# A change to a kernel

A Trainium2 kernel in Tile. Each change is traced through the code before it is run; then its result is given, and at the end why.

## The inputs

From the reference program:

~~~python
D_MODEL = 1024
BATCH = 1
SEQ = 512
DEPTH = 1
ATTN_HEADS = 8
ATTN_HEAD_DIM = 64
ATTN_WIDTH = ATTN_HEADS * ATTN_HEAD_DIM
KV_LATENT = 128
IDX_HEADS = 8
IDX_HEAD_DIM = 64
TOPK_MAX = 256
Q_BLOCK = 128
POOL_WINDOWS = (2, 4, 8, 16)
POOL_GROUP = 128
POOL_WIDTH = len(POOL_WINDOWS) * POOL_GROUP
N_EXPERTS = 32
TOP_K_EXPERTS = 4
D_FF = 1024
SWIGLU_LIMIT = 7.0
SWIGLU_ALPHA = 1.702
MOE_BLOCK = 128
DEEPNORM_ALPHA = (2.0 * DEPTH) ** 0.25
DEEPNORM_BETA = (8.0 * DEPTH) ** -0.25
LN_EPS = 1e-5
N_MOD = 6
IN_SIZES = (ATTN_WIDTH, KV_LATENT, IDX_HEADS * IDX_HEAD_DIM, IDX_HEAD_DIM, IDX_HEADS, POOL_WIDTH, 2 * D_MODEL)
IN_COLS = sum(IN_SIZES)
kernel_name = 'hybrid_dsa_pool_moe_deepnorm_block'
_drawn_inputs = setup_inputs
def setup_inputs(seed: int = 0) -> dict:
    key = jax.random.key(seed)
    ks = jax.random.split(key, 24)
    f32 = jnp.float32
    L, D, E, F, R = DEPTH, D_MODEL, N_EXPERTS, D_FF, KV_LATENT
    nrm = lambda k, shape, s: jax.random.normal(k, shape, f32) * s
    return {
        'x': nrm(ks[0], (BATCH, SEQ, D), 1.0),
        'c': nrm(ks[1], (BATCH, D), 1.0),
        'w_ada': nrm(ks[2], (L, D, N_MOD * D), 0.5 * D ** -0.5),
        'b_ada': nrm(ks[3], (L, N_MOD * D), 0.01),
        'w_in': nrm(ks[4], (L, D, IN_COLS), D ** -0.5),
        'kv_norm_g': 1.0 + nrm(ks[5], (L, R), 0.02),
        'w_uk': nrm(ks[6], (L, R, ATTN_HEADS, ATTN_HEAD_DIM), R ** -0.5),
        'w_uv': nrm(ks[7], (L, R, ATTN_HEADS, ATTN_HEAD_DIM), R ** -0.5),
        'w_pool_group': nrm(ks[8], (L, len(POOL_WINDOWS), POOL_GROUP, POOL_GROUP), POOL_GROUP ** -0.5),
        'pool_scale': 1.0 + nrm(ks[9], (L, POOL_WIDTH), 0.02),
        'w_branch_attn': nrm(ks[10], (L, ATTN_WIDTH, D), ATTN_WIDTH ** -0.5),
        'w_branch_pool': nrm(ks[11], (L, POOL_WIDTH, D), POOL_WIDTH ** -0.5),
        'w_out': nrm(ks[12], (L, D, D), D ** -0.5 * DEEPNORM_BETA),
        'ln1_g': 1.0 + nrm(ks[13], (L, D), 0.02),
        'ln1_b': nrm(ks[14], (L, D), 0.02),
        'w_router': nrm(ks[15], (L, D, E), D ** -0.5),
        'b_router': nrm(ks[16], (L, E), 0.01),
        'w_gate_up': nrm(ks[17], (L, E, D, 2 * F), D ** -0.5),
        'b_gate_up': nrm(ks[18], (L, E, 2 * F), 0.01),
        'w_down': nrm(ks[19], (L, E, F, D), F ** -0.5 * DEEPNORM_BETA),
        'b_down': nrm(ks[20], (L, E, D), 0.01),
        'ln2_g': 1.0 + nrm(ks[21], (L, D), 0.02),
        'ln2_b': nrm(ks[22], (L, D), 0.02),
    }
def setup_inputs(seed=0):
    import zlib
    import numpy as np
    out = dict(_drawn_inputs(seed))
    spreads = {}
    factors = {'b_ada': 5.966,
     'kv_norm_g': 34.57,
     'pool_scale': 119.619,
     'b_router': 22.889,
     'b_gate_up': 55.741,
     'b_down': 39.512,
     'ln2_g': 21.023,
     'ln2_b': 21.408}
    for name, (base, spread) in spreads.items():
        noise = np.random.default_rng([zlib.crc32(name.encode()), seed]).standard_normal(out[name].shape)
        drawn = base * np.exp(spread * noise) if base else spread * noise
        out[name] = __import__('jax').numpy.asarray(drawn.astype(out[name].dtype))
    for name, factor in factors.items():
        out[name] = (out[name] * factor).astype(out[name].dtype)
    return out
~~~

## The kernel

This version passes the check below. Parts that the changes do not touch are left out, as marked.

~~~python
from contextlib import ExitStack
import concourse.bass as bass
import concourse.tile as tile
from concourse import mybir
from concourse.masks import make_identity
from concourse._compat import with_exitstack
import concourse._compat as _compat
def _quiet(msg, *args, **kwargs):
    pass
_compat.warn_once_per_call_stack = _quiet
_compat.log.warn_once_per_call_stack = _quiet
bass.log.warn_once_per_call_stack = _quiet
F32 = mybir.dt.float32
FR = mybir.dt.float32r
BF = mybir.dt.bfloat16
I32 = mybir.dt.int32
AF = mybir.ActivationFunctionType
OP = mybir.AluOpType
AX = mybir.AxisListType
P = 128
S = 512
D = 1024
KD = D // P
NT = S // P
H = 8
HD = 64
R = 128
E = 32
# ... lines 29 to 31 left out
ALPHA = 2.0 ** 0.25
EPS = 1e-5
NEG = -3.0e38
TAKEN = -3.3e38
BIG = 1.0e30
LIMIT = 7.0
# ... lines 38 to 44 stand in the diff
RANKED = tuple(range(FIRST)) + TRIPLE + WIDE[FIRST:] + NARROW
@with_exitstack
def tile_hybrid_block(ctx, tc, x, c, w_ada, b_ada, w_in, kv_norm_g, w_uk, w_uv, w_pool_group,
                      pool_scale, w_branch_attn, w_branch_pool, w_out, ln1_g, ln1_b, w_router,
                      b_router, w_gate_up, b_gate_up, w_down, b_down, ln2_g, ln2_b, out):
    nc = tc.nc
# ... lines 51 to 54 left out
    consts = ctx.enter_context(tc.tile_pool(name="consts", bufs=1))
    stream = ctx.enter_context(tc.tile_pool(name="stream", bufs=1))
    dram = ctx.enter_context(tc.tile_pool(name="dram", bufs=1, space=bass.MemoryType.DRAM))
    keep = ctx.enter_context(tc.tile_pool(name="keep", bufs=1))
    front = ExitStack()
    ft = front.enter_context(tc.tile_pool(name="front", bufs=1))
    ctx.enter_context(tc.manual_schedule())
    def bank(tag, shape=None, dt=F32):
        bufs = {"a": 4, "b": 2, "c": 2}[tag]
        return psum.tile(shape or [P, 512], dt, name="ps_" + tag, tag=tag, bufs=bufs)
# ... lines 65 to 71 stand in the diff
    class Feed:
        def __init__(self):
            self.queue, self.tiles, self.inflight, self.marks, self.limit = [], {}, 0, set(), RAW - 1
        def add(self, key, load, ring=True, after=None):
            self.queue.append((key, load, ring, after))
        def pump(self):
            while self.queue:
                key, load, ring, after = self.queue[0]
                if (ring and self.inflight >= self.limit) or (after is not None and after not in self.marks):
                    return
                self.queue.pop(0)
                self.tiles[key] = load()
                self.inflight += ring
        def done(self):
            self.inflight -= 1
            self.pump()
        def mark(self, name):
            self.marks.add(name)
            self.pump()
    class Weights:
        def __init__(self, at):
            self.at = at
        def gate_up(self, rows):
            def load(w, k):
                nc.sync.dma_start(w, self.matrix(w_gate_up)[k * P:(k + 1) * P, :])
            return [lambda w, k=k: load(w, k) for k in rows]
# ... lines 98 to 100 left out
        def down(self):
            def load(w, q):
                nc.sync.dma_start(w.rearrange("p (a n) -> p a n", a=2), self.matrix(w_down)[
                    q * 2 * P:(q + 1) * 2 * P, :].rearrange("(a p) n -> p a n", p=P))
            return [lambda w, q=q: load(w, q) for q in range(KD // 2)]
    moe = {}
    def expert_of(j):
        if j < FIRST:
# ... lines 109 to 111 left out
            if not box:
                box.append(nc.values_load(moe["perm_i"][0:1, j:j + 1], engines=[mybir.EngineType.SP],
                                          min_val=0, max_val=E - 1))
            return box[0]
        return at
# ... lines 117 to 123 stand in the diff
            late = ("D", j)
        return order + [late]
    def sources_of(order):
        w = [Weights(expert_of(j)) for j in range(E)]
# ... lines 128 to 145 stand in the diff
            chunk["done"] = True
            while self.held and self.held[0]["done"]:
                self.held.pop(0)
                self.load(1)
        def unsplit(self):
            return [c for c in self.queue[:AHEAD + 1] if not c["whole"] and "lo" not in c]
# ... lines 152 to 158 stand in the diff
                return
# ... lines 160 to 166 stand in the diff
                self.release(c)
        def next(self, ahead=AHEAD):
            if self.spent is not None:
                self.release(self.spent)
                self.spent = None
            while self.parts < ahead + 1 and self.unsplit():
                self.fetch()
            c = self.queue.pop(0)
            if not c["whole"]:
                self.parts -= 1
# ... lines 177 to 190 stand in the diff
    warm = slot([P, 1], "warm")
    nc.scalar.activation(warm, ones, AF.Sigmoid)
    cp = slot([12, P], "cp")
    nc.scalar.dma_start(cp[0:8], c.rearrange("b (k p) -> (b k) p", p=P))
    nc.scalar.dma_start(cp[8:12], pool_scale.rearrange("b (k p) -> (b k) p", p=P))
    bada = slot([12, 512], "bada")
    nc.scalar.dma_start(bada, b_ada.rearrange("b (n q) -> (b n) q", q=512))
    def loader(shape, *parts, tile_of=raw_tile, eng=nc.sync):
        def load():
            w = tile_of(shape)
            for view, src in parts:
                eng.dma_start(view(w), src)
            return w
        return load
    whole = lambda w: w
# ... lines 206 to 212 left out
    def add_ada1(o):
        for q in range(4):
            feed.add(("ada1", o, q), loader([P, 2, 2, 512], *[
                (lambda w, i=i: w[:, :, i], w_ada_v[:, 2 * q:2 * q + 2, i, o, :]) for i in range(2)]))
    x_two = [kept([P, 2, D], f"x_{o}") for o in range(2)]
    x_t = [x_two[t // 2][:, t % 2] for t in range(NT)]
    def load_x():
        for t in range(NT):
            nc.sync.dma_start(x_t[t], x2[t * P:(t + 1) * P, :])
    ADA_SLOTS = ("C3", "D1", "B2", "B3")
    def add_ada(g):
        for j in range(4):
            ada_feed.add(("ada2", g, j), loader([P, 2048], (whole, ada_src(1 + g // 2, 4 * (g % 2) + j)),
# ... lines 226 to 230 left out
    def add_cols(key, col, width=256):
        feed.add(key, loader([P, KD, width], (whole, w_in_v[:, :, col:col + width])))
    add_ada1(0)
    feed.add("x", load_x, ring=False)
# ... lines 235 to 237 left out
    feed.add("ada2", lambda: ada_feed.mark(("ada2", -1)), ring=False)
# ... lines 239 to 241 left out
    def small_loads(*rows):
        def load():
            for name, shape, tag, src in rows:
                small[name] = slot(shape, tag, name=name)
                nc.sync.dma_start(small[name], src)
        return load
    feed.add("small", small_loads(("kvg", [P, R], "kvg", kv_norm_g.to_broadcast([P, R])),
# ... lines 249 to 255 left out
    for g in range(4):
        add_cols(("g", 4 + g), G0 + (4 + g) * 256)
        if g == 1:
            feed.add("late", small_loads(("wuv", [P, 512], "wpg", w_uv[0].rearrange("r h d -> r (h d)")),
                                         ("wrt", [P, KD, E], "condp", w_router[0].rearrange("(k p) e -> p k e", p=P)),
                                         ("brt", [P, E], "brt", b_router.to_broadcast([P, E]))),
                     ring=False, after="pooled")
        if g % 2 == 0:
            feed.add(("bp", g // 2), loader([P, 4, 512], (whole, wbp[:, :, g * 256:g * 256 + 512])))
    for g in range(4):
        add_cols(("g", g), G0 + g * 256)
    for g in range(2):
        feed.add(("ba", g), loader([P, 4, 512], (whole, wba[:, :, g * 512:(g + 1) * 512])))
    for g in range(4):
        feed.add(("wo", g), loader([P, KD, 256], (whole, wo[:, :, g * 256:(g + 1) * 256])))
    feed.limit = RAW
    feed.pump()
    feed.limit = RAW - 1
    ident = consts.tile([P, P], F32, name="ident")
    make_identity(nc, ident)
    dist = slot([P, S], "dist")
    nc.gpsimd.iota(dist, pattern=[[1, S]], base=-(S - P), channel_multiplier=-1,
# ... lines 278 to 285 left out
    negm = slot([P, P], "negm")
    nc.vector.tensor_scalar(negm, dist[:, S - P:], 0.0, NEG, op0=OP.is_gt, op1=OP.mult)
    before = slot([P, P], "before", BF)
    nc.vector.tensor_scalar(before, dist[:, S - P:], 0.0, None, op0=OP.is_gt)
# ... lines 290 to 298 left out
    slots = consts.tile([P, P], BF, name="slots")
    nc.vector.tensor_scalar(slots, dist[:, S - P:], row, 1.0, op0=OP.add, op1=OP.add)
# ... lines 301 to 308 left out
    for r, j in enumerate(RANKED):
        nc.gpsimd.memset(order_row[:, j:j + 1], float(r))
    aux = kept([P, NT, E, 6], "aux", BF)
# ... lines 312 to 315 left out
    nc.vector.tensor_scalar(spare, row, float(S), None, op0=OP.add)
    exps = consts.tile([P, E], F32, name="exps")
    nc.gpsimd.iota(exps, pattern=[[1, E]], base=0, channel_multiplier=0, allow_small_or_imprecise_dtypes=True)
    pick_e = consts.tile([P, E], FR, name="pick_e")
    with nc.allow_low_precision("ones and zeros"):
        nc.vector.tensor_reduce(pick_e, ident.rearrange("p (i e) -> p e i", e=E), axis=AX.X, op=OP.add)
# ... lines 322 to 328 left out
    nc.vector.tensor_scalar(fixed, row32, float(FIRST), float(S * E * 2), op0=OP.is_lt, op1=OP.mult)
    pick8 = consts.tile([72, 8], F32, name="pick8")
    nc.vector.tensor_reduce(pick8, ident[0:72, 0:72].rearrange("p (i b) -> p b i", b=8), axis=AX.X, op=OP.add)
    acc_rows = dram.tile([S + P, D], F32, name="acc_rows")
    mod_parts = dram.tile([8, 8, 512], F32, name="mod_parts")
    h2_rows = dram.tile([S, D], F32, name="h2_rows")
    ps = bank("c")
# ... lines 336 to 351 left out
    xT = slot([P, 4, S], "B1", name="xT")
# ... lines 353 to 372 left out
        ps = bank("b", [P, 2, 4])
# ... lines 374 to 380 left out
        ps = bank("c")
# ... lines 382 to 391 left out
    def split(raw, view, width, eng=nc.vector):
        pair = ft.tile([P, 2, KD, width], FR, name="wp", tag="wp", bufs=3)
# ... lines 394 to 398 left out
    units = [("ki", split_ki, whole, HD + H, True)]
# ... lines 400 to 419 left out
    def one_pair():
        key, f, view, width, last = units.pop(0)
        raw = feed.tiles[key]
        if width == 256:
            v = view(raw)
            pair = ft.tile([P, 2, 4, 256], FR, name="wp", tag="wp", bufs=3)
            nc.scalar.activation(pair[:, 0], v, AF.Copy)
            nc.vector.tensor_sub(pair[:, 1], v, pair[:, 0].bitcast(F32))
        else:
            pair = f(raw, view(raw) if view else None, width)
# ... lines 430 to 445 left out
        ps = bank("a")
# ... lines 447 to 451 left out
    turned = [turn_x(k) for k in range(2)]
# ... lines 453 to 477 left out
        ps = [bank(tag) for tag in ("a", "a", "c", "c")]
# ... lines 479 to 495 left out
        ps = [bank("b") for _ in range(2)]
# ... lines 497 to 531 left out
    kiT = slot([P, S], "kiT")
# ... lines 533 to 550 left out
    ps = bank("b", [P, NT, H])
# ... lines 552 to 556 left out
        ps = bank("c", [P, NT, R])
# ... lines 558 to 591 left out
    def pool_window(g, ps):
# ... lines 593 to 599 left out
        pooled = slot([P, S], "pooled")
# ... lines 601 to 616 left out
        ps = proj()
# ... lines 618 to 626 left out
    def branch(w, i, v):
        ps = bank("a")
        cs = slice(i * P, (i + 1) * P)
# ... lines 630 to 669 left out
    def logits(u):
        b, g = units_at[u]
        n = (b + 1) * P
        lg = slot([P, 4, S], f"B{u % 2}", name="lg")
        mx = slot([P, 4], "mx", bufs=2)
        sm = slot([P, 4], "sm", bufs=2)
        for i in range(4):
            h = 4 * g + i
            ps = bank("a")
            nc.tensor.matmul(ps[:, 0:n], ql[h % 2][:, h // 2, :], ckvT[:, 0:n], start=True, stop=True)
            nc.vector.scalar_tensor_tensor(lg[:, i, 0:n], dsel[b], 2.0 ** -(h + 1), ps[:, 0:n],
                                           op0=OP.mult, op1=OP.add)
# ... lines 682 to 689 left out
    def weights(u):
        b, g = units_at[u]
        n = (b + 1) * P
        lg, _, sm = state[u]
# ... lines 694 to 696 left out
    def outputs(u):
        b, g = units_at[u]
        lg = state[u][0]
        o_ps = bank("b")
        def turn(s):
            ps = bank("c")
            for i in range(4):
                nc.tensor.transpose(ps[:, i * P:(i + 1) * P], lg[:, i, s * P:(s + 1) * P], ident)
            (nc.vector.tensor_copy if s % 2 else nc.scalar.copy)(pT[:, s % 2], ps)
# ... lines 706 to 710 left out
        nc.scalar.copy(oT[:, u % 2], o_ps)
    def values(u):
        b, g = units_at[u]
        ps = bank("b", [P, 2, P])
# ... lines 715 to 718 left out
        nc.scalar.copy(ya_raw[:, 2 * g:2 * g + 2, b * P:(b + 1) * P], ps)
# ... lines 720 to 723 left out
    def mod_row(rows, r):
        ps = bank("c")
# ... lines 726 to 749 left out
    ya = [slot([P, 4, S], f"B{i}", FR, name="ya") for i in range(2)]
# ... lines 751 to 757 left out
    g1 = [slot([P, 512], tag, name="gate1") for tag in ("u", "ckvT")]
# ... lines 759 to 765 left out
    def residual(t):
        for o in range(2):
            v = x_t[t][:, o * 512:(o + 1) * 512]
            nc.gpsimd.tensor_mul(v, v, a1[o])
            nc.gpsimd.tensor_add(v, v, b1[o])
        nc.gpsimd.dma_start(acc_rows[t * P:(t + 1) * P, :], x_t[t])
    def fill_rows(r):
        cs = slice((r % 2) * 512, (r % 2 + 1) * 512)
        ps = mod_row(prows, r)
        if r < 2:
            nc.scalar.copy(g1[r], ps)
        elif r < 4:
            nc.vector.tensor_add(b2[:, cs], b2[:, cs], ps)
        else:
            nc.vector.scalar_tensor_tensor(a2[:, cs], ps, 1.0, a2[:, cs], op0=OP.add, op1=OP.mult)
            nc.vector.scalar_tensor_tensor(b2[:, cs], ps, 1.0, b2[:, cs], op0=OP.add, op1=OP.mult)
    def wo_pair(g):
        tags = (("C0", "C1"), ("C3", "B2"), ("D1", "B3"), ("B0", "B1"))[g]
        hi, lo = (slot([P, KD, 256], tag, FR, name="wo") for tag in tags)
        raw = feed.tiles["wo", g]
        nc.scalar.activation(hi, raw, AF.Copy)
        nc.vector.tensor_sub(lo, raw, hi.bitcast(F32))
        feed.done()
        return hi, lo
    mix = [slot([P, 4, S], f"A{i}", FR, name="mix") for i in range(4)]
    def mixed(n, part):
        return mix[2 * part + n // 4][:, n % 4, :]
    def mix_parts(n, m):
        nc.scalar.activation(mixed(n, 0), m, AF.Copy)
        nc.vector.tensor_sub(mixed(n, 1), m, mixed(n, 0).bitcast(F32))
    wop, prev = [], None
    for n in range(KD):
        if n % 2 == 0:
            w = next_pair()
        ps = branch(w, n % 2, ya)
        m = slot([P, S], ("pooled", "kiT")[n % 2], name="m")
        nc.vector.tensor_mul(m, ps, ga[n // 4][:, n % 4, :])
        nc.gpsimd.tensor_add(m, m, yb[n // 4][:, n % 4, :])
        if prev:
            mix_parts(*prev)
        prev = n, m
        if n == 1:
            wop.append(wo_pair(0))
        if n == 5:
            wop.append(wo_pair(1))
        if n >= 2:
            fill_rows((0, 1, 4, 5, 2, 3)[n - 2])
    mix_parts(*prev)
    for g in (2, 3):
        wop.append(wo_pair(g))
# ... lines 816 to 822 stand in the diff
    def spread_of(st):
        mv = kept([P, 2], "ln_mv", bufs=2)
        rs = kept([P, 2], "ln_rs", bufs=2)
        nc.vector.bn_aggr(mv, st)
        nc.scalar.activation(rs[:, 0:1], mv[:, 1:2], AF.Sqrt, bias=eps)
# ... lines 828 to 832 left out
    def aggregate(st, n, v):
        rs = scales(st)
        nc.scalar.activation(n, v, AF.Identity, scale=rs[:, 0:1], bias=rs[:, 1:2])
    mask = kept([P, NT, E], "mask")
    gate = kept([P, NT, E], "gate")
# ... lines 838 to 840 left out
    mask_b = kept([P, NT, E], "mask_b", BF)
    def route(t, h2):
        hT = slot([P, KD, P], "wp", bufs=3, name="h2T")
        box = []
        def turn():
            for i in range(2):
                ps = bank("c")
                for k in range(4):
                    nc.tensor.transpose(ps[:, k * P:(k + 1) * P], h2[:, (4 * i + k) * P:(4 * i + k + 1) * P], ident)
                nc.scalar.copy(hT[:, 4 * i:4 * i + 4, :].rearrange("p k t -> p (k t)"), ps)
        def product():
            box.append(bank("b", [P, E]))
            for k in range(KD):
                nc.tensor.matmul(box[0], hT[:, k, :], small["wrt"][:, k, :], start=(k == 0), stop=(k == KD - 1))
        def choose():
            rl = gate[:, t, :]
            nc.vector.tensor_add(rl, box[0], small["brt"])
            nc.vector.max(top[:, t, :], rl)
            nc.vector.tensor_copy(pick[:, t, 0:4], top[:, t, 0:4])
            nc.vector.match_replace(mask[:, t, :], pick[:, t, :], rl, TAKEN)
            nc.vector.tensor_scalar(mask[:, t, :], mask[:, t, :], TAKEN, None, op0=OP.is_equal)
# ... lines 862 to 900 stand in the diff
    pos_ps = bank("c", [P, NT, E])
    for t in range(NT):
        nc.tensor.matmul(pos_ps[:, t, :], before, mask_b[:, t, :], start=True, stop=(t == 0))
        for u in range(t):
            nc.tensor.matmul(pos_ps[:, t, :], ones_b, mask_b[:, u, :], start=False, stop=(u == t - 1))
    pos1 = kept([P, NT, E], "pos1")
    nc.vector.scalar_tensor_tensor(pos1, pos_ps, 1.0, mask, op0=OP.add, op1=OP.mult)
    front.close()
    mp = ctx.enter_context(tc.tile_pool(name="moe", bufs=1))
    def mt(shape, tag, dt=F32, bufs=1, name=None):
        return mp.tile(shape, dt, name=name or tag, tag=tag, bufs=bufs)
    def slots_of(col, oh=None, narrow=False):
        oh = mt([P, NT, P], "oh", BF, bufs=NB) if oh is None else oh
        for t in range(NT):
            if narrow:
                nc.vector.tensor_scalar(oh[:, t, :].rearrange("p (i s) -> p i s", i=2), slots[:, 0:P // 2].rearrange(
                    "p (o s) -> p o s", o=1).to_broadcast([P, 2, P // 2]), col[:, t:t + 1], None, op0=OP.is_equal)
            else:
                nc.vector.tensor_scalar(oh[:, t, :], slots, col[:, t:t + 1], None, op0=OP.is_equal)
# ... lines 920 to 923 left out
    def rows_of(v, kind="", narrow=()):
        n = v.shape[1]
        rd = mt([P, NB], "sl_rd" + kind, I32, bufs=1 if kind else 3)[:, 0:n]
        nc.vector.scalar_tensor_tensor(rd, v[:, :, 0], float(P), v[:, :, 1], op0=OP.mult, op1=OP.add)
        un = mt([P, NB], "sl_un", bufs=2)[:, 0:n]
        nc.vector.tensor_scalar(un, v[:, :, 2], 1.0, spare, op0=OP.subtract, op1=OP.mult)
        wr = mt([P, NB], "sl_wr" + kind, I32, bufs=1 if kind else 3)[:, 0:n]
        nc.vector.tensor_sub(wr, rd, un)
        for lo, hi in runs_of(narrow):
            for v in (rd[:, lo:hi], wr[:, lo:hi]):
                nc.vector.tensor_scalar(v, v, 2.0, second_half, op0=OP.mult, op1=OP.add)
        return rd, wr
    def runs_of(flags):
        at = [i for i in range(len(flags) + 1) if (i > 0 and flags[i - 1]) != (i < len(flags) and flags[i])]
        return list(zip(at[::2], at[1::2]))
    def gates_of(v, kind=""):
        gt = mt([P, NB], "sl_gt" + kind, bufs=1 if kind else 3)[:, 0:v.shape[1]]
# ... lines 941 to 943 left out
    def units_of(j):
        return [(j, b) for b in range(1 + (j in TRIPLE))]
    def is_narrow(unit):
        return unit[0] in NARROW or unit[1] > 0
    units = [u for j in range(E) for u in units_of(j)]
    lists, ones_of = {}, {}
    def batch(keys, col_of, aux_of, kind="", narrow=()):
        n, ohs = len(keys), []
        narrow = list(narrow) or [False] * n
        for i, key in enumerate(keys):
            ones_of[key] = lambda i=i: ohs[i]
        def finish():
            ps = bank("c", [P, n, 6])
# ... lines 957 to 960 left out
            rd, wr = rows_of(v[:, :, 0:3], kind, narrow)
            gt = gates_of(v[:, :, 3:6], kind)
            for i, key in enumerate(keys):
                lists[key] = rd[:, i:i + 1], wr[:, i:i + 1], gt[:, i:i + 1]
        return [lambda i=i: ohs.append(slots_of(col_of(i), narrow=narrow[i])) for i in range(n)] + [finish]
    def unit_batch(us):
        def col(i):
            j, b = units[us[i]]
            place = (pos1 if j < FIRST else moe["place"])[:, :, j]
            if b == 0:
                return place
            second = mt([P, NT], "second")
            nc.vector.tensor_scalar(second, place, float(P), None, op0=OP.subtract)
            return second
        return batch(us, col, lambda i, t: aux[:, t, units[us[i]][0], :],
                     narrow=[is_narrow(units[u]) for u in us])
    h2_halves, acc_halves = (v.rearrange("r (i n) -> (r i) n", i=2) for v in (h2_rows, acc_rows))
    def tokens(rd, narrow=False):
        xg = mt([P, D // 2 if narrow else D], "xg", bufs=2)
        nc.gpsimd.indirect_dma_start(out=xg, out_offset=None, in_=h2_halves if narrow else h2_rows[:, :],
                                     in_offset=bass.IndirectOffsetOnAxis(ap=rd, axis=0))
        return xg
    def half_T(src, pair, i):
        ps = []
        def turn():
            ps.append(bank("c", [P, 4, P]))
# ... lines 987 to 1011 stand in the diff
                for i in range(n):
                    cs = slice((j * n + i) * 512, (j * n + i + 1) * 512)
                    nc.tensor.matmul(ps[i], a[:, part, k + j, :], m[:, cs], start=first and j == 0 and part == 1,
                                     stop=last and j == 4 // n - 1 and m is lo)
    def both_halves(ps, a, k, w, n, first, last):
        for j in range(4 // (2 * n)):
            c, kk = (k + j) // 4, (k + j) % 4
            for i in range(n):
                for h in range(2):
                    cs = slice((2 * (j * n + i) + h) * 512, (2 * (j * n + i) + h + 1) * 512)
                    nc.tensor.matmul(ps[i][h * 64:(h + 1) * 64], a[:, kk, c * 64:(c + 1) * 64], w["w"][:, cs],
                                     start=first and j == 0, stop=last and j == 4 // (2 * n) - 1)
    halves_pick = {}
    def pick_halves(j):
        halves_pick[j] = mt([P, P], "pick_n", FR, bufs=3)
        nc.vector.tensor_scalar(halves_pick[j], same_half, picked(j).bitcast(F32), None, op0=OP.mult)
    def add_bias(outs, sel, first):
        for out, h, col in outs:
            rows = slice(0, P) if h is None else slice(h * 2 * E, (h + 1) * 2 * E)
            nc.tensor.matmul(out, sel if h is None else sel[rows].to_broadcast([2 * E, P]), bias[rows, col:col + 512],
                             start=first, stop=not first)
    def bias_gu(ps, narrow=False):
        if narrow:
            return [(ps[r], None, r * 512) for r in range(2)]
        return [(ps[2 * r + h], h, r * 512) for h in range(2) for r in range(2)]
    def bias_dn(ps, narrow=False):
        return [(ps[0], None, FF)] if narrow else [(ps[h], h, FF) for h in range(2)]
    def run(hooks, k):
        for f in hooks.get(k, ()):
            f()
    def products_up(pss, xTs, ws, sel, sel_halves, hooks, bias_last=False):
# ... lines 1043 to 1048 left out
        for k in range(KD):
            chunk = ws.next()
            for ps, xT, w in zip(pss, xTs, wide):
                (three if w else both_halves)(ps, xT, k, chunk, len(ps), bias_last and k == 0,
                                               not bias_last and k == KD - 1)
            run(hooks, k)
        if bias_last:
            biases()
    def swiglu(ps, eng=nc.gpsimd):
# ... lines 1058 to 1068 left out
    def add_rows(y, wr, narrow=False):
        nc.gpsimd.indirect_dma_start(out=acc_halves if narrow else acc_rows[:, :], out_offset=bass.IndirectOffsetOnAxis(ap=wr, axis=0),
                                     in_=y, in_offset=None, compute_op=OP.add)
    def products_down(pss, aTs, ws, sel, sel_halves, hooks):
        wide = [len(ps) == 2 for ps in pss]
        for ps, w in zip(pss, wide):
            add_bias(bias_dn(ps, not w), sel if w else sel_halves, True)
        for q in range(KD // 2):
            chunk = ws.next()
            for ps, aT, w in zip(pss, aTs, wide):
                (three if w else both_halves)(ps, aT, 2 * q, chunk, len(ps), False, q == KD // 2 - 1)
            run(hooks, q)
    def finish_down(pss, gts, wrs):
        for ps, gt, wr in zip(pss, gts, wrs):
            y = mt([P, len(ps) * 512], "y", bufs=2)
            for i, p in enumerate(ps):
# ... lines 1085 to 1087 left out
            else:
                for h in range(2):
                    rows = slice(h * 64, (h + 1) * 64)
# ... lines 1091 to 1099 left out
    bias, bias_in = mt([P, FF + 512], "bias", FR), mt([P, FF + 512], "aT", name="bias_in")
    def load_bias():
        for r in range(4):
            rows, h = slice(r * E, (r + 1) * E), r // 2
# ... lines 1104 to 1106 left out
    def bias_parts():
        nc.scalar.activation(bias, bias_in, AF.Copy)
        for r in (1, 3):
            rows = slice(r * E, (r + 1) * E)
            nc.gpsimd.tensor_sub(bias[rows], bias_in[rows], bias[rows].bitcast(F32))
    over = {}
    def counts():
        ps = bank("c", [P, E + 1])
# ... lines 1115 to 1117 left out
        nc.vector.tensor_tensor(all4, *both, op=OP.add)
# ... lines 1119 to 1121 left out
    def rank(ps):
        key, cnt, kc, rk = mt([P, E], "x_le"), mt([P, E], "p_cnt"), mt([P, 1], "p_kc"), mt([P, 1], "p_rank")
        nc.vector.scalar_tensor_tensor(key, ps[:, 0:E], float(E), exps, op0=OP.mult, op1=OP.subtract)
        nc.vector.tensor_scalar(key[:, 0:FIRST], exps[:, 0:FIRST], -1.0, float(S * E * 2), op0=OP.mult, op1=OP.add)
# ... lines 1126 to 1130 left out
        moe["pick"] = mt([P, E], "p_pick", FR)
        nc.vector.tensor_scalar(moe["pick"], order_row, rk, None, op0=OP.is_equal)
        nc.vector.tensor_copy(cnt, ps[:, 0:E])
        over["count"], over["rank"] = cnt, rk
    def permute():
# ... lines 1136 to 1138 left out
        ps = bank("c", [P, E])
# ... lines 1140 to 1143 left out
    def turn_lists():
        turn = []
        for i, v in enumerate((pos1, gate)):
            ps = bank("c", [P, P])
            nc.tensor.transpose(ps, v.rearrange("p t e -> p (t e)"), ident)
            turn.append(mt([P, P], "sw_s", bufs=2, name="p_T"))
            nc.scalar.copy(turn[i], ps)
        moe["turned"] = turn
    def in_order():
        ps = bank("c", [P, 2, P])
        for i in range(2):
            nc.tensor.matmul(ps[:, i], moe["turned"][i], moe["mat"], start=True, stop=True)
# ... lines 1156 to 1159 left out
        parts3(aux[:, :, FIRST:, 3:6], g[:, :, FIRST:], E - FIRST)
    def overflow():
        rk, cnt = bank("c", [P, E]), over["count"]
        nc.tensor.matmul(rk, over["rank"].to_broadcast([P, P]), ident[:, 0:E], start=True, stop=True)
        cap, m = mt([P, E], "p_cap"), mt([P, E], "x_le", name="p_m")
        nc.vector.tensor_scalar(cap, rk, float(len(TRIPLE + WIDE)), 64.0, op0=OP.is_lt, op1=OP.mult)
        nc.vector.tensor_scalar(cap, cap, 64.0, None, op0=OP.add)
        for lim, n in ((FIRST, -64.0), (FIRST + len(TRIPLE), 64.0)):
# ... lines 1168 to 1172 left out
        for i in (1, 2, 3):
            nc.vector.scalar_tensor_tensor(more[:, 0], cnt, float(i * P), more[:, 0], op0=OP.is_gt, op1=OP.add)
# ... lines 1175 to 1182 left out
    def extra(kind, jt):
        le = mt([P, E], "x_le")
        ex = mt([P, 5], kind + "ex")
        nc.vector.tensor_scalar(le, over["cum"], jt, None, op0=OP.is_le)
        nc.vector.tensor_reduce(ex[:, 0:1], le, axis=AX.X, op=OP.add)
        ei = mt([P, 1], kind + "ei", I32)
        nc.vector.tensor_scalar(ei, ex[:, 0:1], float(E - 1), None, op0=OP.min)
        def lists_of():
            nc.vector.tensor_mul(le, le, over["blocks"])
            nc.vector.tensor_reduce(ex[:, 1:2], le, axis=AX.X, op=OP.add)
# ... lines 1193 to 1198 left out
            nc.vector.scalar_tensor_tensor(ex[:, 2:3], ex[:, 1:2], float(P), ex[:, 3:4], op0=OP.mult, op1=OP.add)
# ... lines 1200 to 1208 left out
            nc.vector.tensor_copy(ax[:, :, 0, 0:3], tok_b)
            parts3(ax[:, :, :, 3:6], gv.rearrange("p (t o) -> p t o", o=1), 1)
            for f in batch([kind], lambda i: pv, lambda i, t: ax[:, t, 0, :], kind):
                f()
            sl = mt([P, 1], kind + "sl", FR)
# ... lines 1214 to 1220 stand in the diff
    read(oh0, lambda t: tok_b[:, t, :], ps[:, 0, :])
    rank(numbers)
    v = mt([P, 1, 3], "sl_v0")
    nc.vector.tensor_copy(v, ps)
# ... lines 1225 to 1232 stand in the diff
        nc.vector.scalar_tensor_tensor(gate[:, t, :], gate[:, t, :], 1.0, mask[:, t, :], op0=OP.mult,
                                       op1=OP.mult, accum_out=gsum[:, t:t + 1])
    nc.vector.reciprocal(gsum, gsum)
    for t in range(NT):
# ... lines 1237 to 1249 stand in the diff
        v = mt([P, 1, 3], "sl_v0")
        nc.vector.tensor_copy(v, ps)
        lists[0] = rd0, wr0, gates_of(v, "0")
    prows, gate2 = later_rows(mt([72, 512], "y", bufs=2, name="prows")), mt([P, D], "gate2")
# ... lines 1254 to 1260 stand in the diff
    gathered, xTs, acts, aTs = {}, {(0, 0): xT}, {}, {}
    more_units = list(range(1, len(units)))
    def gather():
        while more_units and len(gathered) < 2 and more_units[0] in lists:
            u = more_units.pop(0)
            gathered[u] = tokens(lists[u][0], is_narrow(units[u]))
# ... lines 1267 to 1280 stand in the diff
        return [begin] + [lambda: fs.pop(0)() for _ in range(1 if narrow else 3)]
    def spread(ph, ks, steps):
        for i, f in enumerate(steps):
            hook(ph, ks[i * len(ks) // len(steps)], f)
    for i, (kind, j) in enumerate(phases):
        if kind == "G":
# ... lines 1287 to 1294 stand in the diff
    for k, f in ((0, steps[0]), (0, steps[1]), (1, first_gates), (1, steps[2]),
                 (1, gather), (3, bias_parts), (7, gather)):
        hook(("G", 0), k, f)
    hook(("G", 1), 3, second_gate)
    u = 3
    while u < len(units):
        j = units[u][0]
        us = list(range(u, min(u + NB, len(units))))
        fs = unit_batch(us)
        at = max(j - 3, 0)
        for k, f in zip((2, 3, 4, 5) if at == 0 else (0, 1, 2, 3), fs[:-1]):
            hook(("G", at), k, f)
        hook(("G", at), 7, fs[-1])
        u = us[-1] + 1
    for j in range(1, E):
        hook(("G", j), 7, gather)
        if KINDS[j] in "NT":
            hook(("G", j - 1), 2, lambda j=j: pick_halves(j))
    hook(("G", 2), 5, overflow)
    def picked(j):
        return (pick_e if j < FIRST else moe["pick"])[:, j:j + 1]
# ... lines 1316 to 1318 left out
    def last_turn():
        oh = ones_of[first_unit[E - 1]]()
        moe["last"] = last = keep.tile([P, 512], F32, name="last", tag="x_0", bufs=1)
        ps = bank("c", [P, NT, P], BF)
        for t in range(NT):
            nc.tensor.transpose(ps[:, t, :], oh[:, t, :], ident_b)
        nc.scalar.copy(last, ps.rearrange("p t s -> p (t s)"))
    hook(("G", E - 1), 4, last_turn)
    for ph in phases:
        kind, j = ph
        last, us = j == E - 1, units_of(j)
        if kind == "G":
            pss = [[bank("b" if b else "a") for _ in range(2 if is_narrow((j, b)) else 4)] for _, b in us]
            products_up(pss, [xTs.pop(u) for u in us], ws, picked(j), halves_pick.get(j), hooks[ph], j == 0)
            ws.halve(1)
# ... lines 1334 to 1345 stand in the diff
            ln2 = free[2]([P, 2, D], name="ln2")
            ln2 = [ln2[:, i] for i in range(2)]
            nc.sync.dma_start(ln2[0], ln2_g.to_broadcast([P, D]))
            load_sums(ys)
            nc.sync.dma_start(ln2[1], ln2_b.to_broadcast([P, D]))
        pss = [[bank("a" if b else "b") for _ in range(1 if is_narrow((j, b)) else 2)] for _, b in us]
        products_down(pss, [aTs.pop(u) for u in us], ws, picked(j), halves_pick.get(j), hooks[ph])
        if not last:
            finish_down(pss, gt, wr)
    nc.scalar.activation(mt([P, 1], "warm"), eps, AF.Sqrt)
    y, last_ones = mt([P, 512], "y", bufs=2), moe["last"]
    for h in range(2):
        rows = slice(h * 64, (h + 1) * 64)
# ... lines 1359 to 1363 left out
    def add_last(t, ps):
        for i in range(2):
            rows = slice(i * 64, (i + 1) * 64)
            nc.tensor.matmul(ps[i], last_ones[rows, t * P:(t + 1) * P], y[rows], start=False, stop=True)
    def statistics(ps):
        st = kept([P, 2, 6], "ln_st", bufs=2)
        for i in range(2):
            nc.vector.bn_stats(st[:, i, :], ps[i])
        return spread_of(st)
    def normal(t, ps, spread):
        rs = scale_of(*spread)
        for i in range(2):
            cs = slice(i * 512, (i + 1) * 512)
            nc.scalar.activation(ys[t][:, cs], ps[i], AF.Identity, scale=rs[:, 0:1], bias=rs[:, 1:2])
    def finished(t, scaler, adder):
        for i, mul, add in zip(range(2), scaler, adder):
            cs = slice(i * 512, (i + 1) * 512)
            mul.tensor_mul(ys[t][:, cs], ys[t][:, cs], ln2[0][:, cs])
            add.tensor_add(ys[t][:, cs], ys[t][:, cs], ln2[1][:, cs])
            nc.sync.dma_start(out2[t * P:(t + 1) * P, cs], ys[t][:, cs])
    def second_norm():
        ps = [[bank(tag) for _ in range(2)] for tag in ("a", "c", "a", "b")]
# ... lines 1386 to 1393 left out
        spread = [statistics(ps[0]), statistics(ps[1])]
        normal(0, ps[0], spread[0])
        spread.append(statistics(ps[2]))
        normal(1, ps[1], spread[1])
        finished(0, (g, g), (v, v))
        spread.append(statistics(ps[3]))
        normal(2, ps[2], spread[2])
        finished(1, (g, g), (v, v))
        normal(3, ps[3], spread[3])
# ... lines 1403 to 1410 left out
    with tc.For_i(0, n_more, 1):
# ... lines 1412 to 1414 left out
        ws = Stream([(f, "W") for f in w.gate_up(range(KD)) + w.down()], ring_slots)
        ws.load(RAW)
        sel = lists_of()
        xT, steps = turned(tokens(lists["l"][0]))
        for f in steps:
            f()
        _, wr, gt = lists["l"]
        ps = [bank("a") for _ in range(4)]
        products_up([ps], [xT], ws, sel, None, {})
        act, aT = swiglu(ps), act_pair()
        for i in range(2):
            for f in half_T(act[i], aT, i):
                f()
        ps = [bank("b") for _ in range(2)]
        products_down([ps], [aT], ws, sel, None, {})
# ... lines 1430 to 1432 left out
        nc.vector.tensor_scalar(jt, jt, 1.0, None, op0=OP.add)
# ... lines 1434 to 1437 left out
def kernel(**inputs):
# ... lines 1439 to 1443 left out
    for name in _INS:
        a = np.ascontiguousarray(inputs[name])
        arrays[f"in_{name}_dram"] = a
        args.append(nc.dram_tensor(f"in_{name}_dram", a.shape, mybir.dt.from_np(a.dtype),
                                   kind="ExternalInput").ap())
    for i, (shape, dtype) in enumerate(_OUTS):
        args.append(nc.dram_tensor(f"out_{i}_dram", shape, mybir.dt.from_np(np.dtype(dtype)),
                                   kind="ExternalOutput").ap())
# ... lines 1452 to 1455 left out
~~~

## The check

Each version is built for the chip and then run in the instruction-level simulator with its race detector on. The run must end, and the outputs must be finite and agree with the reference within bounds. A version can fail by a data race, a semaphore race, a deadlock, NaN or inf, wrong values, a read of memory that it has not written, or a refusal by the build. The simulator fills memory that was never written with NaN and refuses most reads of bytes that still belong to an earlier tile. Tile gives a tile its slot at its first write; tiles of one tag take their slots in the order in which the code first writes them, while other ready work may be reordered; a deadlock over slots is found when the kernel is built. The race detector takes semaphore waits and drains, with what follows from them, as order. Queue order serves between TensorE's matmuls and transposes, except in the row-tile case below; on another engine it does not order a compute instruction's write after an earlier compute instruction's read, whatever the distance. It also counts as data races, when nothing orders them, two engines on one PSUM bank and 32-partition quadrant, reads included; two matmuls from different row tiles of one tiling mode into one bank and quadrant; and two Pool instructions in which different Q7 cores both read or both write the same 16 partitions, the cores being counted from each operand's start partition. A wait on an engine's compute instruction covers its earlier compute instructions. Most reads of SBUF or PSUM bytes last written under another tensor's name are refused, padding included.

## Change 1, to the kernel above

~~~diff
--- before.py
+++ after.py
@@ -38,7 +38,9 @@
 SWI = 1.702
 PAD = 16
 NB = 4
-RAW, RAW2, AHEAD = 4, 4, 2
+RAW, AHEAD = 4, 2
+EARLY, LATE = ("C0", "C1", "C3", "B2"), ("A0", "A1", "A2", "A3")
+LASTING = EARLY + LATE
 KINDS = "SNNNNNNNTNNTNNWWWWWWWWWWWWNNNNNN"
 FIRST = KINDS.count("S")
 TRIPLE, WIDE, NARROW = (tuple(j for j in range(E) if KINDS[j] in kinds) for kinds in ("T", "SW", "N"))
@@ -65,7 +67,7 @@
     def raw_tile(shape):
         return stream.tile(shape, F32, name="raw", tag="raw", bufs=RAW)
     def slot(shape, tag, dt=F32, bufs=1, name=None):
-        pool = stream if tag in ("A0", "A1", "A2", "A3") else ft
+        pool = stream if tag in LASTING else ft
         return pool.tile(shape, dt, name=name or tag, tag=tag, bufs=bufs)
     def kept(shape, name, dt=F32, bufs=1):
         return keep.tile(shape, dt, name=name, tag=name, bufs=bufs)
@@ -117,7 +119,7 @@
     def phases_of():
         order, late = [], None
         for j in range(E):
-            if j in TRIPLE + (E - 1,):
+            if j in TRIPLE + (FIRST, E - 1):
                 order += [late, ("G", j)]
             else:
                 order += [("G", j)] + ([late] if late else [])
@@ -128,18 +130,24 @@
         return [(f, KINDS[j]) for kind, j in order
                 for f in (w[j].gate_up(range(KD)) if kind == "G" else w[j].down())]
     class Stream:
-        def __init__(self, sources, slots):
-            self.sources, self.slots = list(sources), list(slots)
-            self.queue, self.held, self.halved, self.parts = [], [], [], 0
+        def __init__(self, sources, slots, early=()):
+            self.sources, self.slots, self.early = list(sources), list(slots), list(early)
+            self.queue, self.held, self.parts, self.count, self.spent = [], [], 0, 0, None
+            self.split_from = min(i for i, (_, kind) in enumerate(self.sources) if kind not in "SN")
         def load(self, more):
             for _ in range(more):
                 if not self.sources:
                     return
-                w = self.slots[0]()
+                slot_of = self.slots[0]
+                if slot_of in self.early and self.count > self.split_from - AHEAD - 2:
+                    self.slots.pop(0)
+                    continue
+                w = slot_of()
                 self.slots.append(self.slots.pop(0))
                 src, kind = self.sources.pop(0)
                 src(w)
-                chunk = {"w": w, "whole": kind == "N", "kept": kind == "T", "done": False}
+                self.count += 1
+                chunk = {"w": w, "whole": kind in "SN", "kept": kind == "T", "done": False}
                 self.queue.append(chunk)
                 self.held.append(chunk)
         def release(self, chunk):
@@ -152,7 +160,7 @@
         def halve(self, n):
             n = min(n, AHEAD + 1 - sum("hi" in c for c in self.queue))
             for c in [c for c in self.unsplit() if "hi" not in c][:max(n, 0)]:
-                c["hi"] = mt([P, 2048], "w_hi", FR, bufs=AHEAD + 1)
+                c["hi"] = part_tile("w_hi")
                 nc.scalar.activation(c["hi"], c["w"], AF.Copy)
         def fetch(self):
             if not self.unsplit() or self.parts > AHEAD:
@@ -160,7 +168,7 @@
             c = self.unsplit()[0]
             if "hi" not in c:
                 self.halve(1)
-            c["lo"] = mt([P, 2048], "w_lo", FR, bufs=AHEAD + 1)
+            c["lo"] = part_tile("w_lo")
             nc.vector.tensor_sub(c["lo"], c["w"], c["hi"].bitcast(F32))
             self.parts += 1
             if not c["kept"]:
@@ -177,14 +185,17 @@
             if not c["done"]:
                 self.spent = c
             return c
-        spent = None
     def raw_slot(shape=(P, 2048), dt=F32, name="raw"):
         return raw_tile(list(shape))
-    def late_slot(i):
-        if i < RAW2:
-            return lambda shape=(P, 2048), dt=F32, name="raw2": slot(list(shape), f"A{i}", dt, name=name)
-        return lambda shape=(P, 2048), dt=F32, name="raw3": keep.tile(list(shape), dt, name=name, tag="x_1", bufs=1)
-    ring_slots, more_slots = [raw_slot] * RAW, [late_slot(i) for i in range(RAW2)]
+    def slot_at(tag):
+        return lambda shape=(P, 2048), dt=F32, name="raw2": (keep if tag == "x_1" else stream if tag in LASTING else mp).tile(
+            list(shape), dt, name=name, tag=tag, bufs=1)
+    part_tags, part_turn = {"w_hi": ("C0", "C1", "w_hi"), "w_lo": ("C3", "B2", "w_lo")}, {"w_hi": 0, "w_lo": 0}
+    def part_tile(kind):
+        part_turn[kind] += 1
+        return slot_at(part_tags[kind][part_turn[kind] % 3])(dt=FR, name=kind)
+    ring_slots, late_slots, last_slot = [raw_slot] * RAW, [slot_at(tag) for tag in LATE], slot_at("x_1")
+    early_slots = [slot_at(tag) for tag in EARLY + ("w_hi", "w_lo")]
     feed, ada_feed = Feed(), Feed()
     ones = consts.tile([P, 1], F32, name="ones")
     nc.vector.memset(ones, 1.0)
@@ -816,7 +827,7 @@
     for v in a1 + b1:
         nc.gpsimd.tensor_scalar(v, v, ALPHA, None, op0=OP.mult)
     phases = phases_of()
-    ws = Stream(sources_of(phases), ring_slots + more_slots)
+    ws = Stream(sources_of(phases), ring_slots + early_slots[:4] + late_slots, early_slots)
     ws.load(RAW)
     def scales(st):
         return scale_of(*spread_of(st))
@@ -862,39 +873,43 @@
             nc.vector.tensor_copy(mask_b[:, t, :], mask[:, t, :])
             nc.vector.tensor_scalar(rl, rl, top[:, t, 0:1], None, op0=OP.subtract)
         return turn, product, choose
+    st = slot([P, NT, 2, 6], "negm", name="ln1_st")
+    def mix_out(t, g):
+        ps, (hi, lo), ts = bank("a", [P, 256]), wop[g], slice(t * P, (t + 1) * P)
+        for k in range(KD):
+            a_hi, a_lo = mixed(k, 0)[:, ts], mixed(k, 1)[:, ts]
+            nc.tensor.matmul(ps, a_hi, hi[:, k, :], start=(k == 0), stop=False)
+            nc.tensor.matmul(ps, a_hi, lo[:, k, :], start=False, stop=False)
+            nc.tensor.matmul(ps, a_lo, hi[:, k, :], start=False, stop=(k == KD - 1))
+        cs, o, half = slice(g * 256, (g + 1) * 256), g // 2, slice((g % 2) * 256, (g % 2 + 1) * 256)
+        r = slot([P, 256], ("pooled", "kiT")[g % 2], name="r")
+        nc.vector.tensor_mul(r, ps, g1[o][:, half])
+        nc.vector.scalar_tensor_tensor(x_t[t][:, cs], x_t[t][:, cs], ALPHA, r, op0=OP.mult, op1=OP.add)
+        if g % 2:
+            nc.vector.bn_stats(st[:, t, o, :], x_t[t][:, o * 512:(o + 1) * 512])
+    for g in range(2):
+        for t in range(NT):
+            mix_out(t, g)
+        ws.load(2)
     prev = None
     for t in range(NT):
-        ts = slice(t * P, (t + 1) * P)
-        st = kept([P, 2, 6], "ln_st", bufs=2)
-        v = x_t[t]
-        for o in range(2):
-            ps = bank("a", [P, 2, 256])
-            for i in range(2):
-                hi, lo = wop[2 * o + i]
-                for k in range(KD):
-                    a_hi, a_lo = mixed(k, 0)[:, ts], mixed(k, 1)[:, ts]
-                    nc.tensor.matmul(ps[:, i], a_hi, hi[:, k, :], start=(k == 0), stop=False)
-                    nc.tensor.matmul(ps[:, i], a_hi, lo[:, k, :], start=False, stop=False)
-                    nc.tensor.matmul(ps[:, i], a_lo, hi[:, k, :], start=False, stop=(k == KD - 1))
-                if prev and o == 1 and i == 0:
-                    prev[0]()
-            cs = slice(o * 512, (o + 1) * 512)
-            r = slot([P, S], ("pooled", "kiT")[o], name="r")
-            nc.vector.tensor_mul(r, ps.rearrange("p i n -> p (i n)"), g1[o])
-            nc.vector.scalar_tensor_tensor(v[:, cs], v[:, cs], ALPHA, r, op0=OP.mult, op1=OP.add)
-            nc.vector.bn_stats(st[:, o, :], v[:, cs])
+        mix_out(t, 2)
+        if prev:
+            prev[0]()
+        mix_out(t, 3)
         if prev:
             prev[1]()
-        aggregate(st, v, v)
+        v = x_t[t]
+        aggregate(st[:, t], v, v)
         h2 = slot([P, D], "wp", bufs=3, name="h2")
         nc.vector.tensor_mul(h2, v, a2)
         nc.vector.tensor_add(h2, h2, b2)
-        nc.gpsimd.dma_start(h2_rows[ts, :], h2)
+        nc.gpsimd.dma_start(h2_rows[t * P:(t + 1) * P, :], h2)
         residual(t)
         if prev:
             prev[2]()
         prev = route(t, h2)
-    ws.load(RAW2)
+    ws.load(len(late_slots))
     for f in prev:
         f()
     nc.scalar.activation(gate, gate, AF.Exp)
@@ -987,25 +1002,32 @@
             for k in range(4):
                 nc.tensor.transpose(ps[0][:, k, :], src[:, k * P:(k + 1) * P], ident)
         def parts():
+            ks = slice(4 * i, 4 * i + 4)
             if len(pair.shape) == 3:
-                nc.scalar.copy(pair, ps[0])
+                nc.scalar.copy(pair[:, ks], ps[0])
                 return
-            ks = slice(4 * i, 4 * i + 4)
             nc.scalar.activation(pair[:, 0, ks, :], ps[0], AF.Copy)
             nc.vector.tensor_sub(pair[:, 1, ks, :], ps[0], pair[:, 0, ks, :].bitcast(F32))
         return [turn, parts]
-    def act_pair(other=False, narrow=False):
-        shape, dt = ([P, 4, P], F32) if narrow else ([P, 2, KD, P], FR)
+    def act_pair(other=False, narrow=False, whole=False):
+        shape, dt = ([P, 4 if narrow else KD, P], F32) if narrow or whole else ([P, 2, KD, P], FR)
         if other:
             return keep.tile(shape, dt, name="aT2", tag="x_0", bufs=1)
         return mt(shape, "aT", dt)
-    def turned(xg, narrow=False, second=False):
+    def turned(xg, narrow=False, second=False, whole=False):
         if narrow:
             xT = mt([P, 4, P], "xT2") if second else mt([P, 4, P], "xT", bufs=2)
             return xT, half_T(xg, xT, 0)
-        pair = mt([P, 2, KD, P], "xT", FR, bufs=2)
+        pair = mt([P, KD, P], "xT", bufs=2) if whole else mt([P, 2, KD, P], "xT", FR, bufs=2)
         return pair, half_T(xg[:, 0:512], pair, 0) + half_T(xg[:, 512:], pair, 1)
     def three(ps, a, k, w, n, first, last):
+        if w["whole"]:
+            for j in range(4 // n):
+                for i in range(n):
+                    cs = slice((j * n + i) * 512, (j * n + i + 1) * 512)
+                    nc.tensor.matmul(ps[i], a[:, k + j, :], w["w"][:, cs], start=first and j == 0,
+                                     stop=last and j == 4 // n - 1)
+            return
         hi, lo = w["hi"], w["lo"]
         for j in range(4 // n):
             for part, m in ((1, hi), (0, hi), (0, lo)):
@@ -1214,7 +1236,6 @@
             nc.vector.tensor_scalar(sl, row32, ex[:, 0:1], None, op0=OP.is_equal)
             return sl
         return ei, lists_of
-    ws.halve(AHEAD)
     oh0 = slots_of(pos1[:, :, 0], kept([P, NT, P], "oh0", BF))
     numbers = counts()
     ps = bank("c", [P, 1, 3])
@@ -1225,8 +1246,8 @@
     rd0, wr0 = rows_of(v, "0")
     xg = tokens(rd0)
     permute()
-    ws.slots.insert(0, late_slot(RAW2))
-    ws.load(1)
+    ws.slots[:0] = early_slots[4:] + [last_slot]
+    ws.load(3)
     load_bias()
     gsum = kept([P, NT], "gsum")
     for t in range(NT):
@@ -1237,13 +1258,10 @@
         nc.vector.tensor_scalar(gate[:, t, :], gate[:, t, :], gsum[:, t:t + 1], None, op0=OP.mult)
     parts3(aux[:, :, 0:FIRST, 3:6], gate[:, :, 0:FIRST], FIRST)
     turn_lists()
-    ws.fetch()
     in_order()
-    ws.fetch()
-    xT, steps = turned(xg)
+    xT, steps = turned(xg, whole=True)
     for f in steps:
         f()
-    ws.fetch()
     def first_gates():
         ps = bank("c", [P, 1, 3])
         read(oh0, lambda t: aux[:, t, 0, 3:6], ps[:, 0, :])
@@ -1254,7 +1272,7 @@
     def second_gate():
         for i in range(2):
             nc.scalar.copy(gate2[:, i * 512:(i + 1) * 512], mod_row(prows, 6 + i))
-    hooks = {ph: {} for ph in phases}
+    hooks = {ph: {} for ph in phases + [("S", j) for j in range(FIRST)]}
     def hook(ph, k, f):
         hooks[ph].setdefault(k, []).append(f)
     first_unit = {j: units.index((j, 0)) for j in range(E)}
@@ -1267,14 +1285,14 @@
     def turn_steps(unit):
         fs, narrow = [], is_narrow(unit)
         def begin():
-            xTs[unit], steps = turned(gathered.pop(units.index(unit)), narrow, unit[1] > 0)
+            xTs[unit], steps = turned(gathered.pop(units.index(unit)), narrow, unit[1] > 0, unit[0] < FIRST)
             fs.extend(steps)
             fs.pop(0)()
         return [begin] + [lambda: fs.pop(0)() for _ in range(1 if narrow else 3)]
     def act_steps(unit):
         fs, narrow = [], is_narrow(unit)
         def begin():
-            aTs[unit] = act_pair(unit[1] > 0 or unit[0] + 1 in TRIPLE + (E - 1,), narrow)
+            aTs[unit] = act_pair(unit[1] > 0 or unit[0] + 1 in TRIPLE + (FIRST, E - 1), narrow, unit[0] < FIRST)
             for i in range(1 if narrow else 2):
                 fs.extend(half_T(acts[unit][i], aTs[unit], i))
             fs.pop(0)()
@@ -1287,8 +1305,9 @@
             if j:
                 hook(("G", j), 0, gather)
             if j + 1 < E:
-                spread(("G", j), (5, 6, 6, 7) if j == 0 else (4, 5, 5, 6), [f for u in units_of(j + 1) for f in turn_steps(u)])
-        elif j < E - 1:
+                spread(*((("S", j), (0,)) if j < FIRST else (("G", j), (4, 5, 5, 6))),
+                   [f for u in units_of(j + 1) for f in turn_steps(u)])
+        elif FIRST <= j < E - 1:
             before = phases[i - 1]
             spread(before, (1, 2, 2, 3) if before[0] == "G" else (3,), [f for u in units_of(j) for f in act_steps(u)])
     steps = unit_batch([1, 2])
@@ -1334,12 +1353,13 @@
             for u, ps in zip(us, pss):
                 acts[u] = swiglu(ps, nc.vector if last else nc.gpsimd)
             ws.fetch()
+            run(hooks.get(("S", j), {}), 0)
             continue
         _, wr, gt = zip(*[lists[units.index(u)] for u in us])
+        if last or j < FIRST:
+            for f in act_steps((j, 0)):
+                f()
         if last:
-            aTs[j, 0] = act_pair(narrow=True)
-            for f in half_T(acts[j, 0][0], aTs[j, 0], 0):
-                f()
             free = [f for f in ws.slots if f is not raw_slot]
             ys = [f((P, 2, D), name="ys") for f in free[:2]]
             ys = [ys[t // 2][:, t % 2] for t in range(NT)]
~~~

### Trace

1. The hunks, in order.
   - Constants: `RAW2` goes; `EARLY`, `LATE` and `LASTING` appear.
   - `slot`: tags C0, C1, C3 and B2 move from the front pool to `stream`.
   - `phases_of`: expert FIRST (1) joins the group that places the pending down phase before its own G phase.
   - `Stream`: an `early` list, `count` and `split_from`; kind "S" becomes whole (unsplit). `halve`/`fetch` use `part_tile`.
   - Slot helpers: C0/C1/w_hi and C3/B2/w_lo rotate.
   - `ws` gets the four early slots.
   - `mix_out`: g-major output product for g=0 and g=1, `st` in tag "negm", weight loads between groups.
   - `half_T`, `act_pair`, `turned`, `three`: a float32 whole path.
   - Start of the expert part: `halve` and the `fetch` calls removed, three extra slots inserted.
   - Hooks: an ("S", 0) set, with activations of expert 0 turned inline in its D phase.

2. Slot reuse at `mix_out`. `wo_pair(0)` holds C0, C1 and `wo_pair(1)` holds C3, B2. The loop runs g=0 for all four t, then `ws.load(2)`. The ring's four loads came first, so these two go to C0 and C1, whose last readers were just written. After g=1 the next two go to C3 and B2. `ws.load(len(late_slots))` fills A0..A3 after the last `mix_out` has read `mix`. Each new tile follows the old tile's last reader. This closes.

3. Is every `st` element written before `aggregate`? Column o=0 is written at g=1 and o=1 at g=3; both precede `aggregate(st[:, t], v, v)` for that t. Size is 4*2*6*4 = 192 bytes in a tag that holds 512. `r` is [P, 256] in tags of 512 columns. Closed.

4. Slots in the expert part. Loads are 4+4+4, then `ws.slots[:0] = early_slots[4:] + [last_slot]` and three more: 15 chunks in order. `release` pops `held[0]` and `load(1)` uses `slots[0]`, the same chunk's slot, so they stay aligned. A popped early slot uses up one iteration without a load, which matches the slot withdrawn.

5. Can a split part take a slot that still holds a needed raw chunk? KINDS is S, seven N, then T. Order is G0, D0, G1, G2, D1, ..., G7, D6, D7, G8; the first T chunk is index 8*12 = 96 = `split_from`. Early slots are refused when count > 92, so the last chunk in one is index 92. Chunk 96 enters `queue[:3]` when 94 is at the head; by then 93 is the released `spent`. All readers of chunk 92 are written. The first parts take C1 and B2, then w_hi and w_lo, then C0 and C3. Closed, with three parts of each kind as before.

6. Space. The old expert pool held 3*8 + 3*8 = 48 KiB of parts. The new one holds 16 KiB there and 32 KiB in `stream`, and the front pool loses that 32 KiB. No growth.

7. The whole product. `three` with n=4 reads `a[:, k, :]` and four 512-column slices of [P, 2048]; with n=2 it runs j=0,1 over `a[:, 2q+j, :]`. `turned(xg, whole=True)` gives [P, 8, P] float32, and `parts` writes `pair[:, ks]` for 0:4 and 4:8. Operands are all float32, as in `both_halves`. For the up product start falls on k=0 and the bias closes; for the down product the bias opens and stop falls on q=3, j=1. Legal and complete.

8. Hooks for expert 1. `gather` at ("G", 0), k=1 follows `steps[2]`, so `lists[1]` and `gathered[1]` exist before the ("S", 0) hook pops `gathered[1]`. Both xg buffers then hold units 1 and 2; the k=7 gather does nothing. `("G", 1)`, k=0 gathers the next after unit 1's buffer is read. Closed.

9. Activations of expert 0. D0 calls `act_steps((0, 0))` inline: begin plus three covers four functions. `act_pair` uses tag x_0 since 0+1 is in the tuple; `bias_in` in "aT" is not in the way. `bias_parts` at ("G", 0), k=3 precedes the bias matmuls. `lists[0]` comes from `first_gates` at k=1. Fine.

10. What did D0 gain from following G1 that it now loses? In the old order `order += [("G", j)] + [late]` gave G0, G1, D0. Now `order += [late, ("G", j)]` for j=1 gives G0, D0, G1. An unchanged line is `hook(("G", 1), 3, second_gate)`, and `second_gate` does `nc.scalar.copy(gate2[:, ...], mod_row(prows, 6 + i))`. That is the only printed write of `gate2`, a fresh `mt([P, D], "gate2")`. It runs in G1, at k=3.

11. Does D0 read `gate2`? `finish_down(pss, gt, wr)` runs at the end of D0, before G1's `products_up`. Its wide-unit arithmetic is in the omitted lines 1085-1087. The printed structure still constrains it: `residual` has already put `x*a1 + b1` into `acc_rows`, and `add_rows` adds `y` into the same rows with `compute_op=OP.add`. A column gate on the expert sum alone can no longer be applied after that sum is merged with the residual, so `gate2` belongs in `y` before the scatter. Expert 0 is a wide unit with two PSUM halves and forms `y` there. In the old order D0 came just after the hook at ("G", 1), consistent with that hook being its supplier.

12. Could order of execution rescue it? The read is written in the code before any write of `gate2`. Tile orders by traced accesses, so a later write cannot feed an earlier read; at most it waits behind it. The tile has no slot or content from its own name at that read.

13. Related tag: `prows` sits in "y" with two buffers until `second_gate`. D0's `y` takes the second, and D1's follows G1. No cycle there.

14. Weighing: the slot rotation, the whole product and the hooks for unit 1 all close. The moved D0 reads `gate2` ahead of its only printed writer on every schedule, though the reading line itself is omitted. The forecast is a read of never-written memory, G.

Verdict before the run: it reads memory that it has not written, or goes out of bounds (chance of passing: 9 in 100).

### Result

The version read memory that it had not written, or went out of bounds.

~~~text
RuntimeError: Attempt to read data for sbuf tensor gate2_3397 (id: 361) accessed memory that's potentially conflicting with
  - dsel0_453 (line 71, id: 68)
  - dsel1_454 (line 71, id: 69)
  - dsel2_455 (line 71, id: 70)
  - a1_2382 (line 71, id: 254)
~~~

## Trying a fix

Steps 10 to 12 found this. The message's read is of `gate2_3397` (id 361); ids 68, 69, 70 and 254 belong to `dsel0` to `dsel2` and `a1`, earlier front tiles on those bytes. The fill must precede D0's `finish_down`, so its hook moves into D0.

~~~diff
--- before.py
+++ after.py
@@ -1315,5 +1315,5 @@
                  (1, gather), (3, bias_parts), (7, gather)):
         hook(("G", 0), k, f)
-    hook(("G", 1), 3, second_gate)
+    hook(("D", 0), 1, second_gate)
     u = 3
     while u < len(units):
~~~

D0 is a key of `hooks` and `products_down` runs q=1 before `finish_down`, so both halves of `gate2` are written first. `mod_row` takes a "c" bank; the inline activation turns are already written, and the down sums sit in "b". `prows` keeps one of two "y" buffers and has its last read before D0's `y`. The remaining risk is a second fault in the regrouped slots or the whole path that this read hid; counting the slots found none. Chance of passing: 85 in 100.

The patched version passed the check.

The pass confirms that `gate2` is filled early enough with the hook at `("D", 0)`, q = 1; the patched version was not run on a chip. It does not show which instruction reads `gate2`: the cause's need for the fill before `finish_down` rests, like step 11, on left-out lines. The patch cures the fault and takes back no part of the change. Any other q of D0 also precedes `finish_down`. No hunk was tested alone.

## Why change 1 failed

The rule that decides the case is the checker's refusal of a read of another tile's bytes, which the message shows. Before the change the order G0, G1, D0 protected these lines: the hook in G1 came ahead of expert 0's down phase. The new `gate2` lies in the `moe` pool, on bytes that `front.close()` had released.

A chip would be harmed too (inferred, not run): if the left-out lines of `finish_down` read `gate2`, as step 11 infers, D0 would use leftover front-pool data as the gate, and no later write could correct that read.

The trace in hindsight. The forecast was right. Steps 10 to 12 decided it. Step 5 has one wrong index: with 15 slots in turn, chunks 90 to 93 take raw slots, so the last chunk in an early slot is index 88, not 92; its conclusion stands. Recounted: 96 chunks precede the first T chunk (64 gate-up, 32 down), early slots are refused after index 92, and 15 chunks are loaded before the first phase.

Step 11 rested on left-out lines: that `finish_down` applies `gate2` was inferred from `acc_rows` already holding the residual. The result confirms a read of `gate2` too early, though not which instruction reads it. The patched version, with only the hook moved, supports the conclusions of steps 2 to 9 for the checker; step 13 speaks of the hook in G1, which that version no longer has.

To carry over. When a change moves a phase earlier in a schedule built from hooks, list each tile the phase reads and check that the hook that writes it still runs before that read, unchanged hook lines included.
